# A change to a kernel

A Trainium2 kernel in raw Bass. Each change is traced through the code before it is run; then its result is given, and at the end why.

## The inputs

From the reference program:

~~~python
D_MODEL = 1024
BATCH = 1
SEQ = 512
DEPTH = 2
BLOCK = 128
EPS = 1e-6
HEAD_DIM = 64
SB_HEADS = 8
SW_HEADS = 8
SW_KV_HEADS = 2
SW_GROUP = SW_HEADS // SW_KV_HEADS
WINDOW = 128
SB_WIDTH = SB_HEADS * HEAD_DIM
SW_Q_WIDTH = SW_HEADS * HEAD_DIM
SW_KV_WIDTH = SW_KV_HEADS * HEAD_DIM
EVEN_SPLITS = [SB_WIDTH, SB_WIDTH, SB_WIDTH, SW_Q_WIDTH, SW_KV_WIDTH, SW_KV_WIDTH]
EVEN_IN_WIDTH = sum(EVEN_SPLITS)
EVEN_OUT_WIDTH = SB_WIDTH + SW_Q_WIDTH
REL_BUCKETS = 32
REL_MAX_DIST = 128
MLA_HEADS = 16
MLA_NOPE_DIM = 64
MLA_ROPE_DIM = 32
MLA_V_DIM = 64
MLA_Q_RANK = 384
MLA_KV_RANK = 256
MLA_DOWN_WIDTH = MLA_Q_RANK + MLA_KV_RANK + MLA_ROPE_DIM
ROPE_THETA = 10000.0
FFN_HIDDEN = -(-8 * D_MODEL // (3 * 256)) * 256
N_EVEN = (DEPTH + 1) // 2
N_ODD = DEPTH // 2
F32 = jnp.float32
DEPTH_2 = 1
MIX_DIM = D_MODEL
RWKV_HEADS = 8
RWKV_HEAD_DIM = 64
RWKV_DIM = RWKV_HEADS * RWKV_HEAD_DIM
LORA_W = 64
LORA_A = 64
LORA_G = 128
DIFF_HEADS = 4
DIFF_HEAD_DIM = 64
Q_BLOCK = 128
def setup_inputs(seed=0):
    out = dict(first_inputs(seed))
    for name, value in second_inputs(seed + 1).items():
        if name != "x":
            out[name + "_2"] = value
    return out
def setup_inputs(seed=0):
    import zlib
    import numpy as np
    out = dict(_drawn_inputs(seed))
    spreads = {}
    factors = {'even_sinks': 2.958,
     'mla_q_norm': 8.0,
     'mla_kv_norm': 7.014,
     'k_k_2': 8.0,
     'ln_x_b_2': 5.959,
     'lambda_q1_2': 4.301,
     'lambda_k1_2': 4.157,
     'lambda_q2_2': 5.789,
     'conv_b_2': 3.486}
    for name, (base, spread) in spreads.items():
        noise = np.random.default_rng([zlib.crc32(name.encode()), seed]).standard_normal(out[name].shape)
        drawn = base * np.exp(spread * noise) if base else spread * noise
        out[name] = __import__('jax').numpy.asarray(drawn.astype(out[name].dtype))
    for name, factor in factors.items():
        out[name] = (out[name] * factor).astype(out[name].dtype)
    return out
~~~

## The kernel

This version passes the check below. Parts that the changes do not touch are left out, as marked.

~~~python
from contextlib import ExitStack
import math
import numpy as np
import concourse.bass as bass
from concourse import mybir
F32 = mybir.dt.float32
F32R = mybir.dt.float32r
BF16 = mybir.dt.bfloat16
I32 = mybir.dt.int32
ACT = mybir.ActivationFunctionType
ALU = mybir.AluOpType
AX = mybir.AxisListType
P = 128
SEQ = 512
# ... lines 15 to 27 left out
BL = 32
UW = 2048
CONST_COLS = {}
def constants():
# ... lines 32 to 34 left out
    def put(name, a):
        full = np.zeros((P, a.shape[1]), np.float32)
# ... lines 37 to 137 left out
def build(nc, d, out, scratch, stages):
# ... lines 139 to 155 left out
    with ExitStack() as ctx:
        def sb(name, shape, dt=F32):
            return ctx.enter_context(nc.sbuf_tensor(name, shape, dt))
        def sem(name):
            return ctx.enter_context(nc.semaphore(name))
        banks = ctx.enter_context(nc.psum_tensor("banks", [P, 8 * 512], F32))
        bank = [banks[:, 512 * i:512 * (i + 1)] for i in range(8)]
# ... lines 163 to 171 left out
        with nc.sbuf_tensor("under_split", [P, 2 * KT * SEQ], F32) as under_split:
            pass
        XH = sb("XH", [P, KT, SEQ], F32R)
        XL = sb("XL", [P, KT, SEQ], F32R)
# ... lines 176 to 179 left out
        with nc.sbuf_tensor("under_arena", [P, ARENA], F32R) as under_arena:
# ... lines 181 to 185 left out
        ident = C("ident")
# ... lines 187 to 276 left out
        ot_ready = sem("ot_ready")
        ot_turned = sem("ot_turned")
        ot_hi = sem("ot_hi")
# ... lines 280 to 297 left out
        sub_rstd = sem("sub_rstd")
# ... lines 299 to 320 left out
        inv_out = sem("inv_out")
        inv_in = sem("inv_in")
        inv_solved = sem("inv_solved")
        inv_back = sem("inv_back")
        inv_late = sem("inv_late")
# ... lines 326 to 332 left out
        rw_tok = sem("rw_tok")
# ... lines 334 to 393 left out
        def sb_out(t):
            if t == 3:
                return XH[:, t, :], XL[:, t, :]
# ... lines 397 to 451 left out
        shift = RT[:, 2:5, :]
        raw_a, raw_b = (w_raw[:, (first["mix_out"] + i) % 2, :] for i in range(2))
        Ak = raw_a.rearrange("p (a b) -> p a b", b=CH)
        Asub = raw_b[:, 0:1024].rearrange("p (a b) -> p a b", b=BL)
# ... lines 456 to 462 stand in the diff
        KKtok = region(512, 2, 4, CH)
        Tc = region(3 * 4 * CH, 3, 4 * CH)
        Toff = region(4 * BL, 4, BL)
        taken[0] = base2 + 4096
# ... lines 467 to 469 left out
        XTbd = [x.rearrange("p (a b) -> p a b", b=P) for x in (under_split[:, 4096:6144], late_xt)]
# ... lines 471 to 487 left out
        ssd = small[:, 138:154]
# ... lines 489 to 493 left out
        subg = small[:, 158:159]
# ... lines 495 to 517 left out
        OT_TILES = {"even": 4, "mla": 8, "mix2": 4}
        OT_AT = {"even": 4, "mla": 0, "mix2": 4}
# ... lines 520 to 525 left out
        ATT["diff"] = dict(groups=causal_groups(), heads=8, dv=128,
                           q=lambda h: qd[0:66, h, :], k=lambda h: kd[0:66, h, :],
                           v=lambda h, j: vd[j][:, 128 * (h // 2):128 * (h // 2) + 128], scale=0.125, mask=True)
# ... lines 529 to 532 left out
        for s in stages:
            ot_base[s] = n_ot
            n_ot += {"even": 4, "mla": 8, "mix2": 4}.get(s, 0)
        turn_base = {"mix2": 0}
# ... lines 537 to 565 left out
        def x_ready(name, p):
            return {"even": (turned_out, 1 + p + 1), "ffn0": (lin_free, out_tiles("even") + p + 1),
                    "mla": (down_added, down_base["ffn0"] + p + 1), "ffn1": (lin_free, out_tiles("mla") + p + 1),
                    "pre": (down_added, down_base["ffn1"] + p + 1), "post": (lin_free, out_tiles("mix2") + p + 1),
# ... lines 570 to 619 left out
        def latent_pair(pp):
# ... lines 621 to 623 left out
            return XH[:, slot, :], XL[:, slot, :]
# ... lines 625 to 636 left out
            return x[:, 0:2 * P * tiles].rearrange("p (k s) -> p k s", k=2)
        def chunk(n):
            return slice(n * CH, (n + 1) * CH)
        def base_of(h):
# ... lines 641 to 646 stand in the diff
            return 2 * (t // 2) + r
        def quarter(q):
            return slice(BL * q, BL * (q + 1))
        def pairs(x):
# ... lines 651 to 653 left out
        def two_banks(b, at=0):
            both = banks[:, 512 * b:512 * (b + 2)].rearrange("p (e x) -> p e x", e=2)
# ... lines 656 to 662 left out
        def XT(c):
            return XTbd[c // 4][:, 4 * (c % 4):4 * (c % 4) + 4, :]
# ... lines 665 to 670 left out
        inv = nc.dram_tensor("inverse_blocks", (3, P, BL * BL), F32, kind="Internal").ap()
# ... lines 672 to 689 left out
        def _(sp):
            sp.dma_start(con[:, 0:2 * P], d["const_cols"][:, 0:2 * P]).then_inc(setup_loaded, 16)
            sp.dma_start(vrow[:, :, :], d["vec_rows"].rearrange("(a p) n -> p a n", p=P)).then_inc(setup_loaded, 16)
            def load(slot, src):
                kt, n = src.shape[1], src.shape[2]
                dst = w_raw[:, slot, 0:kt * n].rearrange("p (t n) -> p t n", n=n)
                sp.dma_start(dst, src).then_inc(w_loaded[slot], 16)
            def load_plain(u):
                if u >= 2:
                    sp.wait_ge(w_lo_ready, u - 1)
                load(u % 2, units[u][1])
            def by_block(i):
                return inv[i].rearrange("(n q) (r j) -> q r n j", q=4, j=BL)
            def inverse_blocks():
                sp.wait_ge(rw_ak, 4)
                for q in range(4):
                    sp.dma_start(by_block(0)[q], Ak[quarter(q), :, quarter(q % 2)]).then_inc(inv_out, 16)
                sp.wait_ge(inv_out, 64)
                sp.dma_start(Asub.rearrange("p a b -> p (a b)"), inv[0]).then_inc(inv_in, 16)
# ... lines 709 to 722 stand in the diff
            def load_x(f):
                sp.dma_start(xtok[:, :, P * f:P * (f + 1)],
                             d["x"][0].rearrange("(a p) n -> p a n", p=P)[:, :, P * f:P * (f + 1)])\
                    .then_inc(x_loaded[min(f, KT - 2)], 16)
# ... lines 727 to 730 left out
            sp.dma_start(*half_unit(0)).then_inc(w_first, 16)
            for f in range(1, 4):
                load_x(f)
            sp.dma_start(*half_unit(1)).then_inc(w_loaded[0], 16)
# ... lines 735 to 737 left out
            sp.dma_start(con[:, 2 * P:nconst], d["const_cols"][:, 2 * P:nconst]).then_inc(consts_loaded, 16)
            u = 2
            while u < NU:
                stage = units[u][0]
                if stage.endswith("_up"):
# ... lines 743 to 745 left out
                    with sp.Fori(1, HT // 2) as i:
                        for c, w in enumerate((gate, up)):
                            sp.wait_ge(w_lo_ready, i * 2 + (u + c - 1))
                            load((u + c) % 2, w[:, bass.ds(i * 256, 256)].rearrange("(t p) n -> p t n", p=P))
                    u += HT
                elif stage.startswith("ffn"):
# ... lines 752 to 754 left out
                    with sp.Fori(1, 5) as i:
                        for c in range(2):
                            sp.wait_ge(w_lo_ready, i * 2 + (u + c - 1))
# ... lines 758 to 761 left out
                else:
                    if u == first["mix_out"]:
                        inverse_blocks()
                        sp.wait_ge(rw_al, 2)
                    if u == first["mix_out"] + 1:
                        sp.wait_ge(rw_t, NCH)
                    load_plain(u)
                    u += 1
            for t in range(ST):
                rows = slice(P * t, P * (t + 1))
                for n in range(2):
                    if t == ST - 1 and n == 1:
                        sp.wait_ge(normed_out, KT + 1)
                    else:
                        sp.wait_ge(out_added, 2 * t + n + 1)
                    cols = slice(512 * n, 512 * (n + 1))
                    sp.dma_start(out[0][rows, cols], fin[:, t, cols]).then_inc(stored, 16)
            sp.wait_ge(stored, 16 * 2 * ST)
        @block.gpsimd
        def _(pool):
# ... lines 782 to 798 left out
            pool.dma_start(sinks, d["even_sinks"].broadcast_to([P, 8])).then_inc(side_loaded, 16)
# ... lines 800 to 806 left out
            for n in range(16):
# ... lines 808 to 810 left out
                pool.tensor_tensor(weights, weights, wrinv[:, n % 4, :].unsqueeze(2).broadcast_to([P, 2, 256 - lo]),
                                   ALU.mult).then_inc(wn_w, 1)
            for s in stages:
                if s == "ffn0":
                    pool.wait_ge(sb_olo, 4)
                    pool.dma_start(posb.bitcast(I32), d["positions"].broadcast_to([P, SEQ])).then_inc(pos_loaded, 16)
                if s in ("ffn0", "ffn1"):
                    sum_squares(s)
                    if s == "ffn1":
                        pool.dma_start(lamv[:, 0:256], d["lambdas"].broadcast_to([P, 256])).then_inc(side_loaded, 16)
                if s == "ffn2":
                    sum_squares("post")
                    at = vcol["ln_ffn_post_2"]
                    gains = d["vec_rows"][at:at + KT, :].rearrange("a p -> (a p)").unsqueeze(0)
                    pool.wait_ge(normed_out, KT)
                    pool.dma_start(gain_row, gains.broadcast_to([P, D])).then_inc(side_loaded, 16)
# ... lines 827 to 835 left out
                if s == "mix2":
# ... lines 837 to 858 left out
                    pool.memset(XTbd[0], 0.0).then_inc(rw_zero, 1)
                    pool.wait_ge(inv_in, 16)
# ... lines 861 to 872 left out
                    pool.tensor_copy(Xs, XTs.rearrange("p a b -> p b a")).then_inc(inv_solved, 1)
# ... lines 874 to 910 left out
        def _(act):
# ... lines 912 to 927 left out
            def square(j, src, scale):
                if j >= 3:
                    act.wait_ge(sq_used, summed(j - 2))
                act.activation(squares[:, j % 3, :], src, ACT.Square, scale=scale).then_inc(sq_ready, 1)
# ... lines 932 to 935 left out
            def high(name, p):
                k = tile_at(name, p)
                act.wait_ge(*x_ready(name, p))
                act.activation(XH[:, k, :], X[:, k, :], ACT.Copy, scale=gain_of(name, k)).then_inc(norm_hi, 1)
# ... lines 940 to 947 left out
            def up_split():
# ... lines 949 to 951 left out
                act.activation(w_hi[:, u % 2, :], w_raw[:, u % 2, :], ACT.Copy).then_inc(w_hi_ready, 1)
            def turned_kept(k):
                act.wait_ge(turned, 10 + k + 1)
                act.activation(X[:, k, :], bank[TURN_BANK[k]][:, :], ACT.Copy).then_inc(turned_out, 1)
            def own_split(u):
# ... lines 957 to 959 left out
                act.activation(own_hi, w_raw[:, u % 2, :], ACT.Copy).then_inc(w_hi_ready, 1)
            def reciprocal_root(name, to=rstd, eps=epsb[:, 0:1]):
                act.wait_ge(ss_ready, norm_use[name] + 1)
                link(act.activation(to, bank[7][:, :], ACT.Ln, bias=eps))
                act.activation(to, to, ACT.Exp, scale=-0.5).then_inc(rstd_ready, 1)
            def attention(name, between=lambda n: None):
                A = ATT[name]
                groups, g0, h0 = A["list"], A["g0"], A["h0"]
                def evacuate(n):
# ... lines 969 to 974 left out
                    act.activation(PTb[:, g % 2, lo:hi], bank[3 + g % 2][:, lo:hi], ACT.Copy).then_inc(at_pt, 1)
                for n, (h, gi, tiles) in enumerate(groups):
# ... lines 977 to 983 left out
                    for i, k0, nk, c in tiles:
                        last = act.activation(Pb[:, g % 3, c:c + P * nk], src[:, c:c + P * nk], ACT.Exp,
                                              bias=negm[:, hh % 2, i:i + 1],
                                              scale=A["scale"],
# ... lines 988 to 993 left out
            def latent_attention(half):
                A = ATT[f"mla{half}"]
                groups, g0 = A["list"], A["g0"]
                def evacuate(n):
# ... lines 998 to 1003 left out
                    act.activation(PTm[:, g % 4, lo:hi], bank[3 + g % 2][:, lo:hi], ACT.Copy).then_inc(at_pt, 1)
                def pair_high(p):
                    act.wait_ge(at_o, g0 + 6 * p + 6)
                    pp = 4 * half + p
                    act.activation(latent_pair(pp)[0], bank[5 + pp % 2][:, :], ACT.Copy).then_inc(ot_hi, 1)
# ... lines 1009 to 1026 left out
            def banded_attention():
                def evacuate(n):
# ... lines 1029 to 1032 left out
                    act.activation(PTw[:, n % 4, 0:2 * P * tiles], bank[n % 2][:, 0:2 * P * tiles],
                                   ACT.Copy).then_inc(wn_pt, 1)
# ... lines 1035 to 1053 left out
            def even_out_high(m):
                t, at = EVEN_OUT[m]
                act.wait_ge(wn_o, 8 if m < 2 else 16)
                act.activation(XH[:, 4 + t, :], bank[at][:, :], ACT.Copy).then_inc(ot_hi, 1)
# ... lines 1058 to 1067 left out
            def query_key_high(n):
                act.wait_ge(lin_free, lin_base["even"] + n + 1)
                act.activation(under_arena[:, sb_tile(n)], arena[:, sb_tile(n, True)], ACT.Copy).then_inc(sb_round, 1)
# ... lines 1071 to 1092 left out
            def out_pair(t):
# ... lines 1094 to 1096 left out
                act.activation(sb_out(t)[0], bank[SBOUT][:, :], ACT.Copy).then_inc(sb_ohi, 1)
# ... lines 1098 to 1112 left out
            def even():
                high("even", 0)
                act.wait_ge(w_first, 16)
                act.activation(w_hi[:, 0, 0:1024], w_raw[:, 0, 0:1024], ACT.Copy).then_inc(w_hi_ready, 1)
# ... lines 1117 to 1119 left out
                act.activation(w_hi[:, 0, 1024:2048], w_raw[:, 0, 1024:2048], ACT.Copy).then_inc(w_hi_ready, 1)
# ... lines 1121 to 1126 left out
                for t in range(ST):
                    act.activation(xtok[:, t, :], xtok[:, t, :], ACT.Square,
                                   scale=1.0 / 32, accum_out=xsq[:, t:t + 1]).then_inc(sq_ready, 1)
# ... lines 1130 to 1141 left out
            def ffn_hidden_split(s, u0, j):
                for c in range(2):
                    k = 2 * j + c
                    to = XH[:, k % 4, :] if j else early_hi[:, c, :]
                    act.activation(to, hid[:, k, :], ACT.Copy).then_inc(hs_hi, 1)
            def ffn(s):
# ... lines 1148 to 1150 left out
                def up_high(i, last=False):
# ... lines 1152 to 1156 left out
                    act.activation(w_hi[:, (u0 + 1) % 2, :], w_raw[:, (u0 + 1) % 2, :], ACT.Copy).then_inc(w_hi_ready, 1)
                def body(i):
# ... lines 1159 to 1170 left out
                    else:
                        act.wait_ge(w_loaded[u0 % 2], i * 16 + 16 * (u0 // 2 + 2))
                        act.wait_ge(g_ready, i * 2 + (h0 + 2))
                        act.activation(w_hi[:, u0 % 2, :], w_raw[:, u0 % 2, :], ACT.Copy).then_inc(w_hi_ready, 1)
# ... lines 1175 to 1203 left out
                with act.Fori(0, 4) as i:
                    for c in range(2):
# ... lines 1206 to 1208 left out
                        act.activation(w_hi[:, slot, :], w_raw[:, slot, :], ACT.Copy).then_inc(w_hi_ready, 1)
                        for e in range(2):
                            act.activation(XH[:, 2 * c + e:2 * c + e + 1, :],
                                           hid[:, bass.ds(i * 4 + (4 + 2 * c + e), 1), :], ACT.Copy).then_inc(hs_hi, 1)
# ... lines 1213 to 1222 left out
                if s == "ffn2":
                    for t in range(ST):
                        for n in range(2):
                            i = 2 * t + n
                            act.wait_ge(down_ready, down_base["ffn2"] + i + 1)
                            act.activation(junk[i], bank[i][:, :], ACT.Square, scale=1.0 / 32,
# ... lines 1229 to 1231 left out
                        act.activation(frstd[:, t:t + 1], frstd[:, t:t + 1], ACT.Exp, scale=-0.5).then_inc(rstd_ready, 1)
            def mla():
# ... lines 1234 to 1246 left out
                for k in range(3):
                    act.wait_ge(xh_free, xh_freed["mla"] + k + 1)
                    act.activation(XH[:, k, :], cq[:, k, :], ACT.Copy, scale=gain_of("q", k)).then_inc(norm_hi, 1)
                reciprocal_root("q", to=rstd1)
                L += 6
                for half in range(2):
                    for u in tok_units(f"mla_q{half}"):
                        split(u + 1)
                        for t in range(4):
                            h = 4 * (u - first[f"mla_q{half}"]) + t
                            act.wait_ge(lin_ready, L + h + 1)
                            act.activation(qc[0:64, h, :], bank[(L + h) % 4][0:64, :], ACT.Copy).then_inc(lin_act, 1)
# ... lines 1259 to 1261 left out
                        if half == 0 and u == first["mla_q0"]:
                            for i in range(2):
                                act.wait_ge(kv_normed, i + 1)
                                act.wait_ge(xh_free, xh_freed["mla"] + 3 + i + 1)
                                act.activation(XH[:, 3 + i, :], cq[:, 3 + i, :], ACT.Copy).then_inc(norm_hi, 1)
                    L += 8
                    for u in tok_units(f"mla_kv{half}"):
                        split(u + 1)
                        for t in range(4):
                            act.wait_ge(lin_ready, L + t + 1)
                            act.activation(kc[0:64, 2 * t, :], bank[(L + t) % 4][0:64, :], ACT.Copy).then_inc(lin_act, 1)
                    if half == 0:
                        act.wait_ge(krope_ready, 1)
                        act.activation(kc[64:128, :, :], krope[64:128, :].unsqueeze(1).broadcast_to([64, 8, SEQ]),
                                       ACT.Copy).then_inc(krope_spread, 1)
# ... lines 1277 to 1279 left out
            def mix2():
                act.wait_ge(gains_ready, 1)
                feed("pre")
                L = lin_base["mix2"]
# ... lines 1284 to 1291 left out
                act.activation(rstd1, rstd1, ACT.Exp, scale=-0.5).then_inc(first_rstd, 1)
                reciprocal_root("pre", eps=eps2)
                for u in rw:
                    if u > rw[1]:
                        split(u + 1)
                    for t in range(2):
                        j = 2 * (u - rw[0]) + t
                        act.wait_ge(lin_free, L + j + 1)
                        act.activation(rwkv_tile(j), shift[:, j % 3, :], ACT.Identity,
                                       scale=mu1[:, j:j + 1]).then_inc(lin_act, 1)
# ... lines 1302 to 1313 left out
                for t in range(4):
                    if t >= 1:
                        act.wait_ge(rw_keys, t)
                    act.activation(RT[:, 1, :], kk[:, t, :], ACT.Square, scale=V("k_k_2", t)).then_inc(rw_sqs, 1)
                    if t >= 1:
                        act.wait_ge(rw_rk, t)
                    act.activation(RT[:, 3, :], aa[:, t, :], ACT.Identity, scale=V("k_a_2", t),
# ... lines 1321 to 1324 left out
                    act.activation(RT[:, 2, :], RT[:, 4, :], ACT.Exp, scale=DS)
                    act.activation(RT[:, 4, :], RT[:, 4, :], ACT.Exp, scale=-DS)
                    act.activation(RT[:, 0, :], RT[:, 0, :], ACT.Exp, scale=-DS).then_inc(rw_exp, 1)
# ... lines 1328 to 1330 left out
                    link(act.activation(RT[:, 1, :], RT[:, 1, :], ACT.Ln, scale=2.0 ** 30))
                    act.activation(RT[:, 1, :], RT[:, 1, :], ACT.Exp, scale=-0.5, bias=epsb[:, 2:3]).then_inc(rw_rn, 1)
                act.wait_ge(rw_facl, 1)
                act.activation(fac[:, :, 0:NCH - 1], facl[:, :, 0:NCH - 1], ACT.Exp, scale=-DS)
                act.wait_ge(rw_rk, 4)
                attention("diff")
                def off_diagonal(c):
# ... lines 1338 to 1340 left out
                    for h in range(2):
                        r = quarter(2 * h + 1)
                        m = act.activation(Toff[r, :, :], pairs(off_block(c)[r, :]), ACT.Copy, scale=-1.0)
                    m.then_inc(rw_tl, 1)
                def values_by_token(c):
                    act.wait_ge(rw_turn, 2 * c + 1)
                    if c >= 2:
                        act.wait_ge(rw_y, c - 1)
                    act.activation(VAtok[:, c % 2, :, :, :].rearrange("p a t d -> p (a t d)"), bank[6][:, :],
                                   ACT.Copy).then_inc(rw_tok, 1)
                def keys_by_token(c):
                    act.wait_ge(rw_turn, 2 * c + 2)
# ... lines 1353 to 1375 stand in the diff
                    act.activation(U, compact(1, 4 * CH), ACT.Copy).then_inc(rw_uc, 1)
                    if c == NCH - 1:
                        split(first["mix_out"])
                    if c + 1 < NCH:
                        off_diagonal(c + 1)
                        keys_by_token(c + 1)
                        values_by_token(c + 1)
# ... lines 1383 to 1386 left out
                def group_rstd(t):
# ... lines 1388 to 1390 left out
                    link(act.activation(XiT[:, t % 2, :], bank[VAR[t % 2]][:, :], ACT.Ln, scale=1.0 / 64,
                                        bias=epsb[:, 3:4]))
                    act.activation(XiT[:, t % 2, :], XiT[:, t % 2, :], ACT.Exp, scale=-0.5).then_inc(gn_rstd, 1)
                def group_high(t):
                    act.wait_ge(gn_out, t + 1)
                    act.activation(XH[:, t, :], Xi[:, t % 2, :], ACT.Copy).then_inc(gn_hi, 1)
# ... lines 1397 to 1416 left out
            for s in stages:
                {"even": even, "mla": mla, "mix2": mix2}.get(s, lambda: ffn(s))()
        @block.vector
        def _(dve):
# ... lines 1421 to 1432 left out
            def low(name, p):
                k = tile_at(name, p)
                dve.wait_ge(norm_hi, split_base[name] + p + 1)
                dve.scalar_tensor_tensor(XL[:, k, :], X[:, k, :], gain_of(name, k), XH[:, k, :].bitcast(F32),
                                         ALU.mult, ALU.subtract).then_inc(norm_lo, 1)
            def columns(n):
                dve.wait_ge(rcol_turned, n)
                link(dve.tensor_copy(rcol.unsqueeze(2), bank[5][:, :].rearrange("p (a b) -> p a b", b=P)[:, :, 0:1]))
            def attention(name, between=lambda n: None):
                A = ATT[name]
                groups, g0, h0 = A["list"], A["g0"], A["h0"]
                last_gi = len(A["groups"]) - 1
                def maxima(n):
# ... lines 1446 to 1456 left out
                    dve.tensor_scalar(negm[:, hh % 2, i0:i1 + 1], rowmax[:, hh % 2, i0:i1 + 1], -A["scale"], None,
                                      ALU.mult).then_inc(at_m, 1)
                def head_end(h):
# ... lines 1460 to 1462 left out
                    if h == 7:
                        dve.wait_ge(at_on, hh)
                    link(dve.reciprocal(rinv, rsum[:, hh % 2, :]))
                    if h % 2:
# ... lines 1467 to 1482 stand in the diff
                    if h == 7:
                        last.then_inc(sub_sum, 1)
                    else:
                        link(last)
# ... lines 1487 to 1498 left out
            def banded_attention():
                def maxima(n):
# ... lines 1501 to 1505 left out
                    if i < 2:
                        dve.tensor_copy(Sw[:, n % 2, :, 256:257], two_heads(nsinks, pair).unsqueeze(2))
# ... lines 1508 to 1526 left out
            def even_out_low(m):
                t, at = EVEN_OUT[m]
                dve.wait_ge(ot_hi, ot_base["even"] + m + 1)
                dve.tensor_tensor(XL[:, 4 + t, :], bank[at][:, :], XH[:, 4 + t, :].bitcast(F32),
# ... lines 1531 to 1574 left out
            def even():
# ... lines 1576 to 1590 left out
                for u in tok_units("even_qkv"):
                    split(u + 1)
                    j = u - first["even_qkv"]
                    if j == 0:
                        for t in range(ST):
                            dve.wait_ge(sq_ready, t + 1)
                            dve.tensor_scalar(sq_acc[:, P * t:P * (t + 1)], ident, xsq[:, t:t + 1], None, ALU.mult)\
# ... lines 1598 to 1697 left out
            def ffn(s):
# ... lines 1699 to 1711 left out
                def body(i):
# ... lines 1713 to 1736 left out
                    for c in range(2):
# ... lines 1738 to 1744 left out
                        dve.tensor_tensor(hid[:, bass.ds(i * 2 + c, 1), :], sg[:, c, :].unsqueeze(1),
                                          other.unsqueeze(1), ALU.mult).then_inc(hid_done, 1)
# ... lines 1747 to 1764 left out
                with dve.Fori(0, 4) as i:
                    for c in range(2):
# ... lines 1767 to 1770 left out
                        for e in range(2):
                            j = 2 * c + e
                            dve.wait_ge(hs_hi, i * 4 + (hs0 + j + 1))
                            dve.tensor_tensor(XL[:, j:j + 1, :], hid[:, bass.ds(i * 4 + (4 + j), 1), :],
                                              XH[:, j:j + 1, :].bitcast(F32), ALU.subtract).then_inc(hs_lo, 1)
# ... lines 1776 to 1865 left out
            def latent_attention(half):
                A = ATT[f"mla{half}"]
# ... lines 1868 to 1888 left out
                def pair_low(p):
                    pp = 4 * half + p
                    hi, lo = latent_pair(pp)
                    dve.wait_ge(ot_hi, ot_base["mla"] + pp + 1)
# ... lines 1893 to 1969 left out
            def mix2():
# ... lines 1971 to 2019 left out
                strict = C("strict").unsqueeze(1).broadcast_to([P, NCH, CH])
# ... lines 2021 to 2082 left out
            def decays(t):
# ... lines 2084 to 2089 left out
                link(dve.tensor_copy(cmid[:, t, :].unsqueeze(2), cs[:, :, CH // 2 - 1:CH // 2]))
                link(dve.tensor_tensor(cs, cs, cmid[:, t, :].unsqueeze(2).broadcast_to([P, NCH, CH]), ALU.subtract))
                dve.tensor_copy(cend[:, t, :].unsqueeze(2), cs[:, :, CH - 1:CH])
# ... lines 2093 to 2106 left out
            def rwkv_chunks():
                incl, strict = (C(n).unsqueeze(1).broadcast_to([P, 4, CH]) for n in ("incl", "strict"))
# ... lines 2109 to 2119 left out
                def inverse(c):
                    dve.wait_ge(rw_xx, c + 1)
                    for h in range(2):
                        m = dve.tensor_copy(XT(c)[quarter(2 * h), :, quarter(2 * h + 1)],
# ... lines 2124 to 2154 stand in the diff
                        if c == 0:
                            dve.tensor_tensor(by_pair(new), two_banks(2), by_pair(rate), ALU.mult).then_inc(rw_st, 1)
                        else:
                            link(dve.tensor_tensor(by_pair(new), by_pair(S[:, c % 2, :, :]), two_banks(2), ALU.add))
# ... lines 2159 to 2164 stand in the diff
                def finish(t):
                    y = vv[:, t, :]
                    dve.wait_ge(gn_rstd, t + 1)
                    if t >= 2:
# ... lines 2169 to 2173 left out
                def low(t):
                    dve.wait_ge(gn_hi, t + 1)
                    dve.tensor_tensor(XL[:, t, :], Xi[:, t % 2, :], XH[:, t, :].bitcast(F32), ALU.subtract)\
# ... lines 2177 to 2190 left out
            dve.tensor_copy(identR[:, :], ident).then_inc(setup_ready, 1)
# ... lines 2192 to 2194 left out
            for s in stages:
                {"even": even, "mla": mla, "mix2": mix2}.get(s, lambda: ffn(s))()
        @block.tensor
        def _(pe):
# ... lines 2199 to 2203 left out
            def columns(name, src=rstd):
                pe.wait_ge(rstd_ready, norm_use[name] + 1)
                for s in range(ST):
                    m = pe.transpose(bank[5][:, P * s:P * (s + 1)], src[:, P * s:P * (s + 1)], ident)
                m.then_inc(rcol_turned, 1)
            def feature_tile(u, kt, n, cols, M, x0, L, first_k=True, last_k=True, release=False, to=None):
                hi, lo = wv(u, n, kt)
                to = L % 4 if to is None else to
                for k in range(kt):
                    for j, (w, x) in enumerate(((hi, XH), (hi, XL), (lo, XH))):
# ... lines 2214 to 2218 left out
            def feature_pair(u, n, cols, L, name):
                hi, lo = wv(u, n, KT)
                for p in range(KT):
                    k = tile_at(name, p)
                    pe.wait_ge(norm_lo, split_base[name] + p + 1)
                    for t in range(2):
                        for j, (w, x) in enumerate(((hi, XH), (hi, XL), (lo, XH))):
# ... lines 2226 to 2229 left out
            def token_tile(u, kt, n, cols, N, x0, s, L, to=None):
                hi, lo = wv(u, n, kt)
                to = L % 4 if to is None else to
                for k in range(kt):
                    for j, (w, x) in enumerate(((hi, XH), (hi, XL), (lo, XH))):
# ... lines 2235 to 2237 left out
            def late_unit(u, cols, L):
                hi, lo = wv(u, 256, KT)
                for k in range(KT):
                    for j, x in enumerate((XH, XL)):
                        pe.matmul(bank[L % 4][:, :], cols(hi, k), x[:, k, :], start=(k == 0 and j == 0), stop=False)
                unit(u)
                for k in range(KT):
                    m = pe.matmul(bank[L % 4][:, :], cols(lo, k), XH[:, k, :], start=False, stop=(k == KT - 1))
# ... lines 2246 to 2263 left out
            def attention(name, between=lambda n: None):
                A = ATT[name]
# ... lines 2266 to 2279 left out
                def turn(n):
# ... lines 2281 to 2285 left out
                    for i, k0, nk, c in tiles:
                        for j in range(nk):
                            s = slice(c + P * j, c + P * (j + 1))
                            m = pe.transpose(bank[3 + g % 2][:, s], Pb[:, g % 3, s], ident)
# ... lines 2290 to 2317 left out
            def latent_attention(half, L):
                A = ATT[f"mla{half}"]
# ... lines 2320 to 2823 left out
            def mix2():
# ... lines 2825 to 2913 left out
            def fill(n, b=1):
                for _ in range(n):
                    pe.matmul(bank[b][:, :], ident, con[:, 0:512], start=True, stop=True)
            def rwkv_chunks():
# ... lines 2918 to 2929 left out
                def turn_values():
                    for i in range(2):
                        pe.transpose(bank[6][:, part(i, P)], Tc[:, 1, part(i, P)], ident)
                    for i in range(2):
                        m = pe.transpose(bank[6][:, part(2 + i, P)], Tc[:, 2, part(i, P)], ident)
                    m.then_inc(rw_turn, 1)
                def turn_keys(c):
                    at = 4 * CH if c else 0
                    for i in range(2):
                        m = pe.transpose(bank[0 if c else 3][:, at + P * i:at + P * (i + 1)],
                                         Tc[:, 0, part(i, P)], ident)
# ... lines 2941 to 2987 left out
                    return m
                def off_diagonal(c):
                    pe.wait_ge(rw_al, min(c, 1) + 1)
                    if c == 0:
# ... lines 2992 to 2997 stand in the diff
                                          Xc[quarter(2 * h), 4 * c + t, :], start=True, stop=True)
# ... lines 2999 to 3006 stand in the diff
                            m = pe.matmul(inverse_block(c)[quarter(2 * h), part(t, BL)], Toff[r, t, :], XT(c)[r, t, r],
                                          start=True, stop=True)
                    m.then_inc(rw_xx, 1)
# ... lines 3010 to 3016 stand in the diff
                pe.wait_ge(rw_rk, 4)
                pe.wait_ge(rw_keys, 4)
                for t in range(4):
                    key_key(0, t, 0)
# ... lines 3021 to 3026 left out
                m.then_inc(rw_a2, 1)
                key_rate(0, 1).then_inc(rw_a2, 1)
                pe.wait_ge(rw_vbd, 1)
# ... lines 3030 to 3046 stand in the diff
                    last = c == NCH - 1
                    if c >= 1:
                        pe.wait_ge(rw_st, c)
# ... lines 3050 to 3065 left out
                                    out_state(c - 1, t + 1, 1)
                    pe.wait_ge(rw_xt, c + 1)
                    if not last:
# ... lines 3069 to 3083 stand in the diff
                        pe.wait_ge(rw_yc, c)
                    out_values(c, 0)
                    out_values(c, 2)
                    pe.wait_ge(rw_uc, c + 1)
# ... lines 3088 to 3103 left out
                    else:
                        pe.wait_ge(rw_am, 2 * c + 3)
                        pe.wait_ge(rw_tok, 2 * c + 4)
# ... lines 3107 to 3122 left out
            def group_norm(L, last_values):
# ... lines 3124 to 3136 left out
                def rows(k, start=False, stop=False):
                    for t in range(2):
                        for j, (w, x) in enumerate(((hi, XH), (hi, XL), (lo, XH))):
# ... lines 3140 to 3165 left out
            for j in range(3):
                m = pe.transpose(bank[0][:, P * j:P * (j + 1)], vrow[:, j, :], ident)
            m.then_inc(turned, 1)
            for s in stages:
                {"even": even, "mla": mla, "mix2": mix2}.get(s, lambda: ffn(s))()
# ... lines 3171 to 3194 left out
~~~

## The check

Each version is built for the chip and then run in the instruction-level simulator with its race detector on. The run must end, and the outputs must be finite and agree with the reference within bounds. A version can fail by a data race, a semaphore race, a deadlock, NaN or inf, wrong values, a read of memory that it has not written, or a refusal by the build. The simulator fills memory that was never written with NaN and refuses most reads of bytes that still belong to an earlier tile.

## Change 1, to the kernel above

~~~diff
--- before.py
+++ after.py
@@ -456,7 +456,7 @@
         XTs = raw_b[:, 1024:2048].rearrange("p (a b) -> p a b", b=BL)
         Xs = Asub
         Xc = XTs
-        otok_d = under_split[:, 6144:8192].rearrange("p (a b) -> p a b", b=512)
+        otok_d = under_split[:, 6144:8192].rearrange("p (b a d) -> p a b d", b=4, a=4)
         outer = NS.rearrange("p a b -> p (a b)")
         taken[0] = base2
         KV = region(512, 2, 4, CH)
@@ -641,6 +641,9 @@
             return 64 * (h % 2)
         def side(h):
             return slice(CH * h, CH * (h + 1))
+        diff_turned = banks[:, 1024:2048].rearrange("p (e x) -> p e x", e=2)[:, :, 256:512]
+        def diff_part(x, t):
+            return x[:, 4 + t, :].rearrange("p (e x) -> p e x", e=2)
         def token_side(t):
             return side(t % 2)
         def token_slot(t, r):
@@ -709,14 +712,21 @@
                 sp.wait_ge(inv_solved, 1)
                 sp.dma_start(inv[1], XTs.rearrange("p a b -> p (a b)")).then_inc(inv_in, 16)
                 sp.wait_ge(inv_solved, 2)
-                sp.dma_start(inv[2], Xs.rearrange("p a b -> p (a b)")).then_inc(inv_out, 16)
+                solved = Xs.rearrange("p a b -> p (a b)")
+                sp.dma_start(inv[2][0:32], solved[0:32]).then_inc(inv_out, 16)
                 sp.wait_ge(inv_in, 32)
                 sp.wait_ge(rw_zero, 1)
                 for q in range(4):
-                    sp.dma_start(XTbd[0][quarter(q), :, quarter(q)], by_block(1)[q][:, 0:16, :]).then_inc(inv_back, 16)
+                    sp.dma_start(XTbd[0][quarter(q), 0:8, quarter(q)], by_block(1)[q][:, 0:8, :]).then_inc(inv_back, 16)
+                sp.dma_start(inv[2][32:P], solved[32:P]).then_inc(inv_in, 16)
                 sp.wait_ge(inv_out, 80)
                 for q in range(4):
-                    sp.dma_start(Xc[quarter(q), :, :], by_block(2)[q]).then_inc(inv_back, 16)
+                    sp.dma_start(Xc[quarter(q), 0:8, :], by_block(2)[q][:, 0:8, :]).then_inc(inv_back, 16)
+                sp.wait_ge(inv_in, 48)
+                for q in range(4):
+                    sp.dma_start(Xc[quarter(q), 8:32, :], by_block(2)[q][:, 8:32, :]).then_inc(inv_late, 16)
+                for q in range(4):
+                    sp.dma_start(XTbd[0][quarter(q), 8:16, quarter(q)], by_block(1)[q][:, 8:16, :]).then_inc(inv_late, 16)
                 sp.wait_ge(rw_zero, 2)
                 for q in range(4):
                     sp.dma_start(XTbd[1][quarter(q), :, quarter(q)], by_block(1)[q][:, 16:32, :]).then_inc(inv_late, 16)
@@ -1353,23 +1363,20 @@
                     act.activation(KKtok[:, c % 2, :, :], turned_keys(c), ACT.Copy).then_inc(rw_tok, 1)
                 def diff_out(t):
                     act.wait_ge(ot_turned, turn_base["mix2"] + t + 1)
-                    act.activation(XH[:, 4 + t, :], bank[t][:, :], ACT.Copy, scale=subg).then_inc(ot_hi, 1)
+                    act.activation(diff_part(XH, t), diff_turned, ACT.Copy, scale=subg).then_inc(ot_hi, 1)
+                keys_by_token(0)
+                values_by_token(0)
                 act.wait_ge(sub_sum, 1)
                 link(act.activation(ssd, ssd, ACT.Ln, scale=1.0 / 128, bias=epsb[:, 1:2]))
                 act.activation(ssd, ssd, ACT.Exp, scale=-0.5).then_inc(sub_rstd, 1)
-                keys_by_token(0)
-                values_by_token(0)
-                diff_out(0)
-                diff_out(1)
                 off_diagonal(0)
                 for c in range(NCH):
                     act.wait_ge(rw_p, 2 * c + 1)
                     if c >= 1:
                         act.wait_ge(rw_u, c)
                     act.activation(by_pair(Pn), two_banks(0), ACT.Copy, scale=-1.0).then_inc(rw_pc, 1)
-                    if c == 0:
-                        diff_out(2)
-                        diff_out(3)
+                    if 1 <= c <= 4:
+                        diff_out(c - 1)
                     act.wait_ge(rw_u, c + 1)
                     if c >= 1:
                         act.wait_ge(rw_y, c)
@@ -1467,16 +1474,16 @@
                         link(dve.tensor_scalar(rinv, rinv, lam[:, 2:3], None, ALU.mult))
                     o = bank[5 + hh % 2][:, 0:4 * dv].rearrange("p (i v) -> p i v", v=dv)
                     r = rinv.unsqueeze(2).broadcast_to([P, 4, dv])
-                    dst = otok_d[:, :, 128 * (h // 2):128 * (h // 2) + 128]
+                    dst = otok_d[:, :, h // 2, :]
                     if h % 2:
                         dst = odt
                     dve.tensor_tensor(dst, o, r, ALU.mult).then_inc(at_on, 1)
                 def difference(h):
-                    full = otok_d[:, :, 128 * (h // 2):128 * (h // 2) + 128]
+                    full = otok_d[:, :, h // 2, :]
                     dve.wait_ge(at_on, h0 + h + 1)
                     link(dve.tensor_tensor(full, full, odt, ALU.subtract))
                 def squared(h):
-                    full = otok_d[:, :, 128 * (h // 2):128 * (h // 2) + 128]
+                    full = otok_d[:, :, h // 2, :]
                     link(dve.tensor_tensor(odt, full, full, ALU.mult))
                 def square_sum(h):
                     last = dve.tensor_reduce(ssd[:, 4 * (h // 2):4 * (h // 2) + 4], odt, AX.X, ALU.add)
@@ -2124,31 +2131,30 @@
                                             pairs(inverse_block(c)[quarter(2 * h), :]))
                     m.then_inc(rw_xt, 1)
                 def diff_low(t):
-                    dve.wait_ge(ot_turned, turn_base["mix2"] + 4)
+                    dve.wait_ge(ot_turned, turn_base["mix2"] + t + 1)
                     dve.wait_ge(ot_hi, ot_base["mix2"] + t + 1)
-                    dve.scalar_tensor_tensor(XL[:, 4 + t, :], bank[t][:, :], subg, XH[:, 4 + t, :].bitcast(F32),
+                    dve.scalar_tensor_tensor(diff_part(XL, t), diff_turned, subg, diff_part(XH, t).bitcast(F32),
                                              ALU.mult, ALU.subtract).then_inc(ot_lo, 1)
                 def added(c):
                     dve.wait_ge(rw_y, c + 1)
                     y = vv[:, :, chunk(c)]
                     dve.tensor_tensor(y, y, compact(7), ALU.add).then_inc(rw_yc, 1)
+                def diff_scaled(h):
+                    o = otok_d[:, :, h, :]
+                    if h == 0:
+                        dve.wait_ge(sub_rstd, 1)
+                    dve.tensor_tensor(o, o, ssd[:, 4 * h:4 * h + 4].unsqueeze(2).broadcast_to([P, 4, P]),
+                                      ALU.mult).then_inc(ot_ready, 1)
                 by_keys(0)
                 by_rates(0)
-                dve.wait_ge(sub_rstd, 1)
-                for h in range(4):
-                    o = otok_d[:, :, 128 * h:128 * h + 128]
-                    dve.tensor_tensor(o, o, ssd[:, 4 * h:4 * h + 4].unsqueeze(2).broadcast_to([P, 4, P]),
-                                      ALU.mult).then_inc(ot_ready, 1)
-                diff_low(0)
-                diff_low(1)
                 inverse(0)
-                diff_low(2)
-                diff_low(3)
                 for c in range(NCH):
                     if c >= 1:
                         added(c - 1)
                     if c + 1 < NCH:
                         by_keys(c + 1)
+                        if 1 <= c <= 4:
+                            diff_low(c - 1)
                         new = S[:, (c + 1) % 2, :, :]
                         rate = fac[:, :, c:c + 1].broadcast_to([P, 4, CH])
                         dve.wait_ge(rw_s, c + 1)
@@ -2159,6 +2165,8 @@
                             dve.tensor_tensor(new, new, rate, ALU.mult).then_inc(rw_st, 1)
                         inverse(c + 1)
                         by_rates(c + 1)
+                        if c < 4:
+                            diff_scaled(c)
                 added(NCH - 1)
                 split(first["mix_out"])
             def group_norm():
@@ -2992,6 +3000,8 @@
                         pe.wait_ge(inv_back, 128)
                     else:
                         pe.wait_ge(rw_xt, c)
+                    if c == 2:
+                        pe.wait_ge(inv_late, 192)
                     for t in range(4):
                         for h in range(2):
                             m = pe.matmul(off_block(c)[quarter(2 * h + 1), part(t, BL)], Aq[quarter(2 * h), 4 * c + t, :],
@@ -2999,8 +3009,6 @@
                     m.then_inc(rw_t, 1)
                 def inverse(c):
                     pe.wait_ge(rw_tl, c + 1)
-                    if c == 4:
-                        pe.wait_ge(inv_late, 64)
                     for t in range(4):
                         for h in range(2):
                             r = quarter(2 * h + 1)
@@ -3010,7 +3018,8 @@
                 def diff_out(t):
                     pe.wait_ge(ot_ready, t + 1)
                     for i in range(ST):
-                        m = pe.transpose(bank[t][:, P * i:P * (i + 1)], otok_d[:, i, P * t:P * (t + 1)], ident)
+                        m = pe.transpose(diff_turned[:, i // 2, P * (i % 2):P * (i % 2 + 1)],
+                                         otok_d[:, i, t, :], ident)
                     m.then_inc(ot_turned, 1)
                 def diff_kept(t):
                     pe.wait_ge(ot_lo, ot_base["mix2"] + t + 1)
@@ -3030,17 +3039,12 @@
                 pe.wait_ge(at_on, ATT["diff"]["h0"] + 8)
                 turn_values()
                 turn_keys(0)
-                fill(2)
-                for t in range(4):
-                    if t == 3:
-                        pe.wait_ge(rw_tok, 1)
-                    diff_out(t)
+                fill(1)
                 pe.wait_ge(rw_am, 1)
                 for t in range(4):
                     key_key(1, t, 1)
                 off_diagonal(0)
                 pe.wait_ge(rw_tok, 2)
-                diff_kept(1)
                 from_values(0).then_inc(rw_p, 1)
                 inverse(0)
                 for c in range(NCH):
@@ -3069,15 +3073,15 @@
                         pe.wait_ge(rw_vbd, c + 2)
                         pe.wait_ge(rw_tok, 2 * c + 2)
                         turn_values()
-                    if c == 0:
-                        fill(1, 7)
+                    if 1 <= c <= 4:
+                        diff_out(c - 1)
                     pe.wait_ge(rw_pc, c + 1)
                     state_solved(c)
                     if not last:
                         turn_keys(c + 1)
                         off_diagonal(c + 1)
-                    if c == 0:
-                        diff_kept(3)
+                    if 1 <= c <= 4:
+                        diff_kept(c - 1)
                     if not last:
                         state_values(c)
                     if c >= 1:
~~~

### Trace

1. The diff, hunk by hunk.
   - `otok_d` goes from token-tile-major to head-major over the same columns 6144:8192 of `under_split`.
   - New helpers: `diff_turned` (columns 256:512 of banks 2 and 3) and `diff_part`.
   - SP splits the `inv[2]` store and the `Xc`/`XTbd[0]` loads across `inv_out`, `inv_in`, `inv_back`, `inv_late`.
   - ACT moves token copies forward and runs `diff_out(c - 1)` for c = 1..4.
   - DVE attention indexes `otok_d[:, :, h // 2, :]`. `diff_low` waits for its own turn, and new `diff_scaled(c)` runs for c = 0..3.
   - PE waits `inv_late` 192 in `off_diagonal(2)` and loses the 64 wait in `inverse(4)`. Its transposes go to `diff_turned` inside the loop, and fills are cut.

2. Layout of `otok_d`. `"p (b a d) -> p a b d"` with b=4, a=4 leaves d=128. Head block h occupies 6144+512h through 6144+512h+511, token tile a at offset 128a. The attention store `otok_d[:, :, h // 2, :]` has shape [P,4,128], the shape of `o` and `odt`. The PE reads `otok_d[:, i, t, :]`, a contiguous 128 columns. Writers and readers agree.

3. Does writing `XL` destroy `otok_d`? `under_split` has 2*8*512 = 8192 columns and is released just before `XH` and `XL`, so `XL[:, 4+t, :]` falls on 6144+512t through 6144+512t+511. That is exactly head block t. `diff_low(t)` now waits only `ot_turned` t+1, where the passing code waited for all four. With the old layout each `XL` tile held parts of every head; with the new one it holds only head t, already transposed. `diff_low(0)` at c=1 overwrites block 0, while `diff_scaled(1)` at the end of c=1 touches block 1. The weaker wait is enough because of hunk 1.

4. The inverse DMAs, counted. `inv_out`: four stores give 64, then `inv[2][0:32]` gives 80. `inv_in`: 16, then 32 from `inv[1]`, waited before the new store that makes 48. `inv_back`: 4+4 DMAs give 128. `inv_late`: 4+4+4 give 192. Every earlier increment is waited before another joins the same threshold, or the threshold is the full total.

5. Are rows stored before they are loaded? `by_block` maps row n*4+q, so n = 0..7 reads rows 0..31, stored under `inv_out` 80. n = 8..31 reads rows 32..127, stored under `inv_in` 48. `XTs` is read into `inv[1]` before `Xc` overwrites it (`inv_in` 32). `Asub` is not overwritten before 48.

6. Uses of the late blocks. `off_diagonal(c)` reads `Xc[..., 4 * c + t, :]`: c=0 and 1 use n 0..7, covered by `inv_back` 128; c=2 uses n 8..11, after `inv_late` 192. `XT(c)` for c=0,1 uses 0:8 of `XTbd[0]`; c=2,3 use 8:16; c=4 on uses `XTbd[1]`. `inverse(c)` follows `off_diagonal(c)`, so one 192 wait covers all later uses. DVE copies into `XT(c)` hit `quarter(2h)` rows and `quarter(2h+1)` columns, the DMAs only diagonal blocks: disjoint.

7. Could the earlier 192 wait hang? It includes loads behind `rw_zero` 2, now needed by PE at c=1 rather than c=3. The second memset and the placement of `late_xt` are left out. No printed line ties that increment to a PE step after c=1, so this stays a residual doubt.

8. Banks 2 and 3. At c=1 PE has waited `rw_st` 1 near the loop top, so DVE finished reading `two_banks(2)`; at c=4 it has waited 4, and the increment is on the multiply after the linked add. Then it transposes into both upper halves. ACT reads after `ot_turned` c, DVE after `ot_hi` c. PE passes `diff_kept(c - 1)`, which by the line numbers is only the `ot_lo` wait, before `state_values(c)`. Do `state_solved`, `turn_keys` or `off_diagonal` hit those banks while they are read? `turn_keys(c + 1)` uses bank 0. The other two ran, in the passing version, between the turns in banks 2 and 3 and `diff_kept(3)`, so for those trips they lie elsewhere. A transpose clears accumulate bits across the bank, but the previous state sum is consumed and the next not begun.

9. Removed `rw_tok` 1 wait. Bank 3's lower half holds the turned keys of chunk 0. The next writer is `state_values(0)`, behind `rw_tok` 2. `key_key(1, t, 1)` and `off_diagonal(0)` previously preceded `diff_kept(1)` while banks 0..3 were being read, so they use other banks. The lost `ot_ready` 4 also implied that `by_rates(0)` had finished; `key_key(1, t, 1)` keeps its own `rw_am` 1 wait. Its destination bank is left out, so nothing printed shows a conflict.

10. Cycle test at c=1. DVE ends trip 0 with `diff_scaled(0)`, giving `ot_ready` 1. PE transposes, then waits `rw_pc` 2. ACT gave `rw_pc` before waiting `ot_turned` 1, and copies. DVE does `added(0)` and `by_keys(2)`, then `diff_low(0)`. PE passes `ot_lo` 1 and issues the state sums that feed `rw_s` 2. At c=4 the same runs with counts 4. At c=7 no diff step runs. Closed as far as the printed waits go.

11. Prologue on ACT: token copies now precede the `sub_sum` wait. PE produces them after `at_on`, without needing `sub_rstd`; DVE's `diff_scaled(0)` waits `sub_rstd`. Nothing circular.

12. Operands: `diff_turned` is [P,2,256] and `diff_part` [P,2,256], with token order 256e+x matching i//2 and i%2. Each transpose stays inside one bank. ACT and DVE may read PSUM, and DVE takes only one PSUM tensor.

13. Weighing: the riskiest access is `diff_low(t)` writing `XL` over a live `otok_d`, closed by the head-major layout plus `ot_turned` t+1. Shared banks 2 and 3 are closed by `rw_st` and `ot_lo`. Left over are the unseen second memset and the bank of `key_key`. The forecast is a pass, with deadlock or a race as the remaining risks.

Verdict before the run: it passes the check (chance of passing: 77 in 100).

### Result

The version passed the check. It also gave the right result on a Trainium2 chip.

## Why change 1 passed

A near version read memory that it had not written, or went out of bounds:

~~~text
RuntimeError: Attempt to read data for sbuf tensor under_split (id: 14) accessed memory that's potentially conflicting with
  - XL (line 158, 
~~~

From that version to this one:

~~~diff
--- before.py
+++ after.py
@@ -457,5 +457,5 @@
         Xs = Asub
         Xc = XTs
-        otok_d = under_split[:, 6144:8192].rearrange("p (a b) -> p a b", b=512)
+        otok_d = under_split[:, 6144:8192].rearrange("p (b a d) -> p a b d", b=4, a=4)
         outer = NS.rearrange("p a b -> p (a b)")
         taken[0] = base2
@@ -1475,14 +1475,14 @@
                     o = bank[5 + hh % 2][:, 0:4 * dv].rearrange("p (i v) -> p i v", v=dv)
                     r = rinv.unsqueeze(2).broadcast_to([P, 4, dv])
-                    dst = otok_d[:, :, 128 * (h // 2):128 * (h // 2) + 128]
+                    dst = otok_d[:, :, h // 2, :]
                     if h % 2:
                         dst = odt
                     dve.tensor_tensor(dst, o, r, ALU.mult).then_inc(at_on, 1)
                 def difference(h):
-                    full = otok_d[:, :, 128 * (h // 2):128 * (h // 2) + 128]
+                    full = otok_d[:, :, h // 2, :]
                     dve.wait_ge(at_on, h0 + h + 1)
                     link(dve.tensor_tensor(full, full, odt, ALU.subtract))
                 def squared(h):
-                    full = otok_d[:, :, 128 * (h // 2):128 * (h // 2) + 128]
+                    full = otok_d[:, :, h // 2, :]
                     link(dve.tensor_tensor(odt, full, full, ALU.mult))
                 def square_sum(h):
@@ -2141,5 +2141,5 @@
                     dve.tensor_tensor(y, y, compact(7), ALU.add).then_inc(rw_yc, 1)
                 def diff_scaled(h):
-                    o = otok_d[:, :, 128 * h:128 * h + 128]
+                    o = otok_d[:, :, h, :]
                     if h == 0:
                         dve.wait_ge(sub_rstd, 1)
@@ -3020,5 +3020,5 @@
                     for i in range(ST):
                         m = pe.transpose(diff_turned[:, i // 2, P * (i % 2):P * (i % 2 + 1)],
-                                         otok_d[:, i, P * t:P * (t + 1)], ident)
+                                         otok_d[:, i, t, :], ident)
                     m.then_inc(ot_turned, 1)
                 def diff_kept(t):
~~~

The place most easily broken is `diff_low(t)`, which writes `XL[:, 4 + t, :]` while the scaling and transposing of later heads is still to come. `under_split` has 2·8·512 = 8192 columns and is released just before `XH` and `XL`, so by the layout that the trace and the message support, `XL` tile 4+t covers columns 6144+512t to 6655+512t.

With `rearrange("p (b a d) -> p a b d", b=4, a=4)`, head t fills exactly those 512 columns. `diff_low(t)` waits for `ot_turned` at t+1, so the only attention output it overwrites has already been transposed.

The near version kept `rearrange("p (a b) -> p a b", b=512)`. There each 512-column block is one token tile holding 128 columns of every head. `diff_low(0)`, in trip c=1, would overwrite token tile 0 of heads 1 to 3; `diff_scaled(1)` at the end of that trip then reads, under the name `under_split`, bytes that `XL` has since written. The message names exactly this pair of tensors. The reading instruction is cut off; `diff_scaled(1)` is the likely one. The rule comes from the message and the stated check: in the simulator most reads, under the old name, of bytes that another tensor has since written are refused. The overlap of the allocations alone is not refused, since the passing version also reads `otok_d` inside the columns of `XL`. The differing lines all change only this layout.

The trace in hindsight. The forecast was right. Step 3 decided it: it found the overlap of `XL` with `otok_d` and the head-major layout that makes the wait of t+1 enough. The near version's run confirms that reasoning. Step 7 rested on a left-out memset, which the pass settles in the simulator: the 192 wait is met. Steps 8 and 9 inferred the banks of `state_solved`, `off_diagonal` and `key_key` from the passing order, and step 8 took `diff_kept`, by the line numbers, to be only its `ot_lo` wait; the clean race check settles those doubts for the simulator, and the chip run gave right values.

To carry over. When a wait for all pieces is weakened to a wait for one piece, and the consumer writes over the source's bytes, compute which pieces each destination tile covers: the layout must put exactly the finished piece there.
